# A change to a kernel

A Trainium2 kernel in raw Bass. Each change is traced through the code before it is run; then its result is given, and at the end why.

## The inputs

From the reference program:

~~~python
D_MODEL = 2048
BATCH = 1
SEQ = 512
DEPTH = 1
D_MIX = D_MODEL
NSA_HEADS = 8
NSA_KV_HEADS = 2
NSA_GROUP = NSA_HEADS // NSA_KV_HEADS
NSA_HEAD_DIM = 128
NSA_WIDTH = NSA_HEADS * NSA_HEAD_DIM
NSA_KV_WIDTH = NSA_KV_HEADS * NSA_HEAD_DIM
CMP_BLOCK = 32
CMP_STRIDE = 16
SLC_BLOCK = 64
SLC_TOP_N = 16
WINDOW = 512
SLC_QBLK = 64
WIN_QBLK = 128
RWKV_WIDTH = D_MIX - NSA_WIDTH
RWKV_HEAD_DIM = 64
RWKV_HEADS = RWKV_WIDTH // RWKV_HEAD_DIM
DECAY_LORA = 64
AAA_LORA = 64
SHIFT_COLS = 3 * RWKV_WIDTH + DECAY_LORA + AAA_LORA
NUM_BUCKETS = 32
MAX_DISTANCE = 1024
NORM_EPS = 1e-6
RWKV_GN_EPS = 64e-5
COL_Q = NSA_WIDTH
COL_KV = 6 * NSA_KV_WIDTH
COL_GATE = 3 * NSA_HEADS
COL_ZA = NSA_WIDTH
COL_ZB = RWKV_WIDTH
IN_COLS = COL_Q + COL_KV + COL_GATE + COL_ZA + SHIFT_COLS + COL_ZB
DEPTH_2 = 2
CHUNK = 64
Q_BLOCK = 128
N_MIXERS = 2
EPS = 1e-6
A_HEADS = 16
A_NOPE = 128
A_ROPE = 64
A_QK = A_NOPE + A_ROPE
A_V = 128
A_Q_LORA = 512
A_KV_LORA = 512
A_WIDTH = A_HEADS * A_V
def setup_inputs(seed=0):
    out = dict(first_inputs(seed))
    for name, value in second_inputs(seed + 1).items():
        if name != "x":
            out[name + "_2"] = value
    return out
def setup_inputs(seed=0):
    import zlib
    import numpy as np
    out = dict(_drawn_inputs(seed))
    spreads = {}
    factors = {'cmp_pos_k': 8.0,
     'rwkv_ln_b': 3.672,
     'a_norm_2': 8.0,
     'a_q_norm_2': 8.0,
     'a_kv_norm_2': 8.0,
     'a_q_gain_2': 8.0,
     'a_k_gain_2': 8.0,
     'b_norm_2': 4.89,
     'b_q_gain_2': 8.0,
     'b_k_gain_2': 8.0,
     'b_lambda_q2_2': 36.07,
     'b_lambda_k2_2': 9.693,
     'b_subln_2': 178.058,
     'b_lambda_q1_2': 2.824,
     'b_lambda_k1_2': 5.071}
    for name, (base, spread) in spreads.items():
        noise = np.random.default_rng([zlib.crc32(name.encode()), seed]).standard_normal(out[name].shape)
        drawn = base * np.exp(spread * noise) if base else spread * noise
        out[name] = __import__('jax').numpy.asarray(drawn.astype(out[name].dtype))
    for name, factor in factors.items():
        out[name] = (out[name] * factor).astype(out[name].dtype)
    return out
~~~

## The kernel

This version passes the check below. Parts that the changes do not touch are left out, as marked.

~~~python
from contextlib import ExitStack, contextmanager
import numpy as np
import concourse.bass as bass
from concourse import mybir
F32 = mybir.dt.float32
F32R = mybir.dt.float32r
I32 = mybir.dt.int32
ALU = mybir.AluOpType
ACT = mybir.ActivationFunctionType
AX = mybir.AxisListType.X
P = 128
T = 512
TB = T // P
D = 2048
KT = D // P
# ... lines 16 to 22 left out
NPAIR = RW // P
# ... lines 24 to 47 left out
    at, out = 0, {}
# ... lines 49 to 57 left out
        at, w = cols[name]
# ... lines 59 to 101 left out
        at = base
# ... lines 103 to 120 left out
class Kernel:
# ... lines 122 to 124 left out
        at = [aligned(nc)]
# ... lines 126 to 133 left out
        self.XHT, self.XLT = ([x[:, c, :] for c in range(KT)] for x in (self.XH, self.XL))
# ... lines 135 to 141 left out
        at = aligned(nc)
# ... lines 143 to 145 left out
        at = aligned(nc)
# ... lines 147 to 172 left out
    def sem(self, name):
        if self.scoped is None:
            return self.ctx.enter_context(self.nc.semaphore(name))
        self.scoped.append(self.nc.alloc_semaphore(name=name))
# ... lines 177 to 185 left out
        at, n = self.cc[name]
# ... lines 187 to 190 left out
        at, out = 0, []
# ... lines 192 to 200 left out
def param_parts(d):
# ... lines 202 to 206 left out
    for b, table in ((0, ROWS0), (1, ROWS1)):
        at = 0
        for name, n in table:
            if name in ("q_gain", "k_gain"):
                src = d[f"a_{name}_2"]
                parts = [(0, 0, src[0:1, 0:P]), (1, 0, src[0:1, P:192]), (1, 64, src[0:1, P:192])]
            elif name == "lam":
                parts = [(i, 0, d[x][0:1, :]) for i, x in enumerate(
                    ("b_lambda_q1_2", "b_lambda_k1_2", "b_lambda_q2_2", "b_lambda_k2_2"))]
            elif name in ("pos_k", "pos_v"):
                parts = [(0, 0, d["cmp_" + name][0, :, :])]
            else:
                v = d[plain[name]]
                v = v[0, :, :].rearrange("h n -> (h n)") if name == "r_k" else v[0, :]
                parts = [(0, 0, v.rearrange("(r c) -> r c", c=P))]
# ... lines 222 to 224 left out
def start(k, st, res_out):
    nc, d, B, C = k.nc, k.d, k.PSB, k.c
    _, xa, tm, dg, ra, cols = k.arena(8 * T, TB * D, 4 * T, TB * P, 2 * P, 16)
# ... lines 228 to 235 left out
    parts = param_parts(d)
# ... lines 237 to 254 left out
    with nc.Block() as block:
        @block.sync
        def _(sp):
            split = k.cc["bones"][0]
            sp.dma_start(k.C[:, 0:split], d["consts"][:, 0:split]).then_inc(small, 16)
# ... lines 260 to 268 left out
            sp.dma_start(k.C[:, split:], d["consts"][:, split:]).then_inc(c_in, 16)
# ... lines 270 to 282 left out
        def _(pe):
# ... lines 284 to 302 left out
            st.pair(pe, (0, 1), PAIR, k.XHT, k.XLT, 0, True, False, ready)
            st.pair(pe, (2, 3), PAIR, k.XHT, k.XLT, 8, False, True, ready)
            pe.wait_ge(r_in, 16 * (len(parts) - 1))
# ... lines 306 to 379 left out
class Stream:
    def __init__(self, k, tag):
# ... lines 382 to 384 left out
        self.s_high, self.s_low, self.s_used = (k.sem(f"{tag}_w_{x}") for x in ("high", "low", "used"))
# ... lines 386 to 388 left out
    def add(self, w, c0, k0, nk, width=P):
        return self.pieces(nk, [(w[k0 * P:(k0 + nk) * P, c0:c0 + width], width)])
    def pieces(self, nk, parts):
        n = len(self.units)
        self.filled[n % 4] += 16 * len(parts)
        self.units.append((parts, nk, sum(width for _, width in parts), self.filled[n % 4]))
        return n
    def used(self, eng, n):
        if n in self.by:
            self.by[n](eng)
        else:
            eng.wait_ge(self.s_used, sum(1 for m in range(n + 1) if m not in self.by))
    def shaped(self, ring, n):
        _, nk, width, _ = self.units[n]
        return ring[n % 4][:, 0:nk * width].rearrange("p (k n) -> p k n", n=width)
# ... lines 404 to 408 left out
        at = 0
# ... lines 410 to 419 left out
    def split_low(self, dve, n):
        if n >= len(self.units):
# ... lines 422 to 440 stand in the diff
        mm = self.nc.tensor.matmul
        for n in units:
            pe.wait_ge(self.s_low, n + 1)
        for c in range(nk):
            ready(k0 + c)
            for n, bank in zip(units, banks):
                wh, wl = self.shaped(self.high, n)[:, c, :], self.shaped(self.low, n)[:, c, :]
                mm(bank[:, :], wh, xh[k0 + c], start=(start and c == 0), stop=False)
                mm(bank[:, :], wh, xl[k0 + c], start=False, stop=False)
                last = mm(bank[:, :], wl, xh[k0 + c], start=False, stop=(stop and c == nk - 1))
                if c == nk - 1:
                    last.then_inc(self.s_used, 1)
    def features(self, pe, n, out, at, xh, xl, k0):
        nk = self.units[n][1]
# ... lines 455 to 457 left out
        for c in range(nk):
            wh, wl = high[:, c, at:at + P], low[:, c, at:at + P]
            mm(out, wh, xh[k0 + c], start=(c == 0), stop=False)
            mm(out, wh, xl[k0 + c], start=False, stop=False)
            last = mm(out, wl, xh[k0 + c], start=False, stop=(c == nk - 1))
        return last
    def tokens(self, pe, n, bank, blocks, xh, xl, k0, start=True, stop=True):
        _, nk, width, _ = self.units[n]
# ... lines 466 to 468 left out
        for j, tb in enumerate(blocks):
            out, t = bank[:, j * width:(j + 1) * width], slice(tb * P, (tb + 1) * P)
            for c in range(nk):
                mm(out, xh[k0 + c][:, t], high[:, c, :], start=(start and j == 0 and c == 0), stop=False)
                mm(out, xl[k0 + c][:, t], high[:, c, :], start=False, stop=False)
                last = mm(out, xh[k0 + c][:, t], low[:, c, :], start=False, stop=(stop and j == len(blocks) - 1 and c == nk - 1))
        return last
def layer1_tiles(st, w):
# ... lines 477 to 486 left out
    for h in range(NH):
        if h + 1 < NH:
            order.append(("query", Q0 + h + 1, (h + 1) * P))
        order.append(("za", ZA0 + h, c_za + h * P))
        order += feats[2 * h:2 * h + 2]
    first = len(order)
# ... lines 493 to 495 left out
        for _, _, c0 in order[0:2]:
# ... lines 497 to 500 left out
    return order, first
class Room:
    def __init__(self, k, at):
        self.at = [0, 0, at]
# ... lines 505 to 518 left out
def nsa(k, st, tiles, ntile, res_out):
    nc, d = k.nc, k.d
    B, C = k.PSB, k.c
# ... lines 522 to 532 left out
    Z, EV, S = room.tiles(2), room.tiles(2), room.tiles(3)
# ... lines 534 to 546 left out
    FBK = (6, 7)
# ... lines 548 to 551 left out
    h_mm, c_c, s_s, hb, o_mm, o_c = (k.sem("cmp_" + x) for x in ("hidden", "const", "sigmoid", "silu", "out", "copied"))
# ... lines 553 to 574 left out
    def last_unit(n):
        return max(unit_at(m) for m in range(n + 1) if unit_at(m) is not None)
    with nc.Block() as block:
        @block.sync
        def _(sp):
            extra = {}
            def later(u, f):
                extra.setdefault(u, []).append(f)
# ... lines 583 to 595 left out
            def store(t):
                sp.wait_ge(evac_d, t + 1)
                j = features.index(t) % 2
                sp.dma_start(k.PROJ[tiles[t][1], :, :], EV[:, j, :]).then_inc(ev_out[j], 16)
# ... lines 600 to 654 left out
        def _(pe):
            mm = nc.tensor.matmul
            def unit(u):
                t = u // 2
                if u % 2 == 0 and t >= 2:
                    pe.wait_ge(evac_d, t - 1)
                st.matmuls(pe, u, B[FBK[t % 2]], k.XHT, k.XLT, 8 * (u % 2), u % 2 == 0, u % 2 == 1)
# ... lines 662 to 762 left out
        def _(act):
# ... lines 764 to 769 left out
            def sigmoid(t):
                kind, c, _ = tiles[t]
                act.wait_ge(st.s_used, 2 * t + 2)
                bank = B[FBK[t % 2]]
                if kind == "gates":
                    A(TM[0:NGATE, :], bank[0:NGATE, :], ACT.Sigmoid).then_inc(a_sig, 1)
                    return
                h = c - ZA0
                if h >= 2:
                    act.wait_ge(s_out, h - 1)
                A(Z[:, h % 2, :], bank[:, :], ACT.Sigmoid).then_inc(a_sig, 1)
# ... lines 781 to 828 left out
        def _(dve):
            V = nc.vector
            TTn, STT, TS = V.tensor_tensor, V.scalar_tensor_tensor, V.tensor_scalar
            def evac(t):
                kind, c, _ = tiles[t]
                dve.wait_ge(st.s_used, 2 * t + 2)
                bank = B[FBK[t % 2]][:, :]
                if kind == "cmp":
                    out = KV[t // 2][:, t % 2, :]
                elif kind == "keys":
                    out = KK[:, (c - KS0) // 4, c % 2, :]
                elif kind == "values":
                    n = 2 * ((c - VS0) // 4) + c % 2
                    if n >= 2:
                        dve.wait_ge(v_t, n - 1)
                    out = EV[:, n % 2, :]
                elif kind == "query":
                    h = c - Q0
                    if h >= 2:
                        dve.wait_ge(s_mm, NI * (h - 1))
                    elif h == 0:
                        dve.wait_ge(h_mm, 2)
                    out = Q[:, h % 2, :]
                elif kind == "feature":
                    m = features.index(t)
                    if m >= 2:
                        dve.wait_ge(ev_out[m % 2], 16 * (m // 2))
                    else:
                        dve.wait_ge(v_t, 4)
                    out = EV[:, m % 2, :]
                else:
                    dve.wait_ge(a_sig, sigmoids.index(t) + 1)
                    if kind == "gates":
                        V.tensor_copy(TM[0:NGATE, :], TM[0:NGATE, :]).then_inc(evac_d, 1)
                    else:
                        z = Z[:, (c - ZA0) % 2, :]
                        TTn(z, bank, z, ALU.mult).then_inc(evac_d, 1)
                    return
                V.tensor_copy(out, bank).then_inc(evac_d, 1)
# ... lines 868 to 940 left out
            for t in range(SET):
                evac(t)
# ... lines 943 to 945 left out
                for f in after.get(t, ()):
# ... lines 947 to 950 left out
            for n in range(NALL):
# ... lines 952 to 955 left out
                if u is not None and n:
                    st.split_low(dve, u + 3)
                if t is not None:
                    evac(t)
# ... lines 960 to 965 left out
class Marks:
    def __init__(self, k, tag, **order):
# ... lines 968 to 970 left out
        self.next = dict.fromkeys(order, 0)
    def wait(self, eng, i, *steps):
        for s in steps if i >= 0 else ():
            e, name = s.split(".")
# ... lines 975 to 979 left out
def rwkv(k, st, tiles, first, OU):
# ... lines 981 to 1005 left out
    TT = take(2 * T).rearrange("p (h j c f) -> p h j c f", h=2, j=2, f=CH)
# ... lines 1007 to 1011 left out
    EV = room.tiles(2)
    NL = len(LEVELS)
    C, B = k.c, k.PSB
# ... lines 1015 to 1023 left out
    S = Marks(k, "rwkvs",
              pool=[f"lot{l}" for l in levels],
              pe=[f"{x}{h}{l}" for l in levels[:-1] for x in "xt" for h in halves] + ["uv"] + [f"{x}{h}{NL - 1}" for x in "xt" for h in halves] + ["pt0", "pt1", "gt", "h", "y", "q"] + [f"s{c}" for c in range(1, NCH - 1)] + ["yf"],
              act=[f"xc{h}{l}" for l in levels for h in halves] + ["uvc", "ptc0", "ptc1"],
              dve=[f"{x}{h}{l}" for l in levels[:-1] for h in halves for x in ("ta", "tb")] + [f"tb{h}{NL - 1}" for h in halves] + ["gti0", "gti1", "hb0", "hb1"] + [f"su{c}" for c in range(1, 4)] + ["qt0", "qt1"] + [f"su{c}" for c in range(4, NCH - 1)])
    E = Marks(k, "rwkvy", pe=["cen", "var", "vt"], act=["yy0", "yy", "sqy", "yc", "vsqrt", "vb", "xh"], dve=["ve", "vrec", "yn", "yb", "yz", "xl"])
# ... lines 1030 to 1032 left out
    evac_d, a_sig, o_spill, x_back = (k.sem("rwkv_" + x) for x in ("evacuated", "sigmoid", "spilled", "x_back"))
    xa_back = [k.sem(f"rwkv_xa_back{j}") for j in range(2)]
    FBK = 4
    KEPT = 3
    NT = [2, 2, 2, 2, 2, 2, 1, 0]
    PRE = 4
    NU = 2 * len(tiles)
    W0 = NU
    OUTB = out_banks(k)
    assert first + PRE + sum(NT) == len(tiles)
    where = {c: t for t, (_, c, _) in enumerate(tiles)}
    sigmoids = [t for t in range(first, len(tiles)) if tiles[t][0] == "zb"]
    def root_bank(i):
        return B[6] if i + 2 < NPAIR else B[7]
    def unit(i, j):
# ... lines 1048 to 1053 stand in the diff
    def blk(b):
        return slice(b * P, (b + 1) * P)
# ... lines 1056 to 1067 left out
    with nc.Block() as block:
        @block.sync
        def _(sp):
            def load(i):
                N.wait(sp, i - 1, "pe.bs", "dve.wc")
                for c0 in (R0, K0, V0):
                    if where[c0 + i] >= first:
# ... lines 1075 to 1079 left out
            def gate(i):
                E.wait(sp, i - 1, "dve.xl")
# ... lines 1082 to 1088 left out
            def store(t):
                sp.wait_ge(evac_d, t - first + 1)
                m = (t - first) % 2
                sp.dma_start(k.PROJ[tiles[t][1], :, :], EV[:, m, :]).then_inc(s_store[m], 16)
            def spill(i):
                E.wait(sp, i, "dve.xl")
                for x, buf in enumerate((SQ, Z)):
                    sp.dma_start(k.MIXD[x][NPAIR + i, :, :], buf).then_inc(o_spill, 16)
            for u in range(2 * first, 2 * (first + PRE)):
                st.load(sp, u + 4)
                if u % 2 == 0 and u > 2 * first:
                    store(u // 2 - 1)
            store(first + PRE - 1)
            for i in range(NPAIR):
                if i + 1 < NPAIR:
                    load(i + 1)
# ... lines 1105 to 1120 stand in the diff
                    back(1, 0, 4, xa_back[0])
                    S.wait(sp, i, "pe.y")
                    back(0, 4, NPAIR, xa_back[1])
                    S.wait(sp, i, "pe.s4")
                    back(1, 4, NPAIR, xa_back[1])
# ... lines 1126 to 1134 left out
            for m in range(2):
                sp.wait_ge(s_store[m], 16 * ((len(tiles) - first + 1 - m) // 2))
        @block.gpsimd
        def _(pool):
            for i in range(NPAIR):
                for l in levels:
                    if l == 1:
                        G.wait(pool, i, "act.gf0", "act.gf1")
                        S.wait(pool, i - 1, f"pe.x1{NL - 1}")
                    elif l > 2:
                        S.wait(pool, i, f"pe.x1{l - 2}")
                    S.did(nc.gpsimd.tensor_tensor(LOT[l % 2], GF, lev(l + 1), ALU.mult), "pool", f"lot{l}")
        @block.tensor
        def _(pe):
# ... lines 1149 to 1154 left out
            def crossed(cs, f):
                for c2 in cs:
                    for p, e in ((0, 0), (1, 1), (0, 1), (1, 0)):
# ... lines 1158 to 1174 stand in the diff
                    elif n == 1:
# ... lines 1176 to 1182 stand in the diff
                    pe.wait_ge(evac_d, j // 2)
                st.matmuls(pe, u, B[FBK], k.XHT, k.XLT, 8 * (u % 2), u % 2 == 0, u % 2 == 1)
# ... lines 1185 to 1209 left out
            def token_major(i, x, bank, src, ready, free):
                N.wait(pe, i, ready, free)
                for c2 in range(TB):
                    last = nc.tensor.transpose(B[bank][:, blk(c2)], src[:, blk(c2)], C("ident"))
# ... lines 1214 to 1226 left out
            def gram(i, j):
# ... lines 1228 to 1232 left out
                for c2 in (2 * j, 2 * j + 1):
                    for n in range(2):
                        last = []
                        for p, e in ((0, 0), (1, 1), (1, 0), (0, 1)):
                            c, at = 2 * c2 + p, 4 * CH * (c2 % 2) + 2 * CH * n
                            last.append(mm(B[2 + e][rows(p), at:at + 2 * CH], (SQN, LW)[n][rows(e), tok(c)], AR[rows(e), :, tok(c)], start=True, stop=True))
# ... lines 1239 to 1277 left out
            def solved(i):
# ... lines 1279 to 1312 left out
            def from_state(i):
# ... lines 1314 to 1318 left out
                S.did(last, "pe", "yf")
            def centred(i):
                E.wait(pe, i, "act.yy")
                if i + 1 < NPAIR:
                    N.wait(pe, i + 1, "dve.bon")
                else:
                    S.wait(pe, i, "act.uvc")
                    E.wait(pe, i - 1, "dve.yn")
                E.did(mm(B[7][:, :], C("cen"), Y, start=True, stop=True), "pe", "cen")
            def variances(i):
                E.wait(pe, i, "act.sqy")
                for b in range(TB):
                    last = mm(B[5][:, 2 * b:2 * b + 2], SQ[:, blk(b)], C("cmask"), start=True, stop=True)
                E.did(last, "pe", "var")
            def out_roots(i):
                E.wait(pe, i, "act.vb")
                if i + 2 < NPAIR:
                    N.wait(pe, i + 2, "dve.nmax")
                elif i + 1 < NPAIR:
                    S.wait(pe, i + 1, "act.uvc")
                E.wait(pe, i - 1, "dve.yn")
# ... lines 1340 to 1345 stand in the diff
            ahead(2)
            key_sums(0)
            ahead(3)
            key_roots(0)
            ahead(4)
# ... lines 1351 to 1353 left out
            ahead(5)
# ... lines 1355 to 1358 left out
            gram(0, 1)
            ahead(6)
# ... lines 1361 to 1377 stand in the diff
                        centred(i - 1)
                    if l == 2 and more:
                        decays(i + 1, 0)
                        decays(i + 1, 1)
                    if l == 3 and tail:
                        variances(i - 1)
# ... lines 1384 to 1395 stand in the diff
                if more:
                    values_turned(i + 1)
                state(i, 2)
# ... lines 1399 to 1405 stand in the diff
                state(i, 5)
                if more:
# ... lines 1408 to 1411 left out
                    bonus_sums(i + 1)
                from_state(i)
# ... lines 1414 to 1427 stand in the diff
            act.wait_ge(w_m, 2)
            A(TW[0:64, :], TW[0:64, :], ACT.Tanh).then_inc(w_t, 1)
# ... lines 1430 to 1438 left out
            def split(i, j):
                if unit(i, j) is not None:
                    st.split_high(act, unit(i, j) + 3)
            def sigmoid(t):
                if t is None or tiles[t][0] != "zb":
                    return
                m = t - first
                act.wait_ge(st.s_used, 2 * t + 2)
                if m >= 2:
                    act.wait_ge(s_store[m % 2], 16 * (m // 2))
                A(EV[:, m % 2, :], B[FBK][:, :], ACT.Sigmoid).then_inc(a_sig, 1)
# ... lines 1450 to 1478 left out
            def out_copy(i):
                S.wait(act, i, "pe.yf")
                E.wait(act, i - 1, "act.xh", "dve.xl")
                for p in halves:
                    E.did(A(odd(Y, p), odd(out_bank(i, p)[:, :], p), ACT.Copy), "act", ("yy0", "yy")[p])
            def out_squares(i):
                E.wait(act, i, "pe.cen")
# ... lines 1486 to 1493 left out
            def out_spread(i):
                E.wait(act, i, "dve.vrec", "pe.var")
                E.did(A(VB.rearrange("p (b e f) -> p b e f", b=TB, e=2), wide(RQ[:, 2, :, :]), ACT.Copy), "act", "vb")
            def high(i):
# ... lines 1498 to 1501 left out
                else:
                    act.wait_ge(st.s_used, NU)
                    x = k.XH[:, i + NPAIR, :]
                E.did(A(x, Y, ACT.Copy), "act", "xh")
            def ahead(j):
                st.split_high(act, 2 * first + j + 3)
            ahead(0)
            ahead(1)
            gates(0, 0)
            squares(0)
            ahead(2)
# ... lines 1513 to 1515 left out
            ahead(3)
            exps(0)
            token_major(0, V_, "V")
            ahead(4)
            token_major(0, B_, "B")
            ahead(5)
# ... lines 1522 to 1524 left out
            ahead(6)
            ahead(7)
            sigmoid(first + 3)
            for i in range(NPAIR):
                more, tail = i + 1 < NPAIR, i > 0
                for l in levels:
                    for h in halves:
                        S.wait(act, i, f"pe.x{h}{l}")
                        if l == 1:
                            S.wait(act, i - 1, f"pe.t{h}{NL - 1}")
                        S.did(A(X[:, HC * h:HC * h + HC, :], B[h][:, 0:HC * CH].rearrange("p (c f) -> p c f", f=CH), ACT.Copy), "act", f"xc{h}{l}")
                    if l == 1 and tail:
                        out_copy(i - 1)
                    if l in (1, 2, 4):
                        split(i, l // 2)
                    if l == 2 and not more:
                        st.split_high(act, W0 + 3)
                    if l == 2 and tail:
                        out_squares(i - 1)
# ... lines 1544 to 1550 stand in the diff
                S.wait(act, i, "pe.uv")
                S.wait(act, i - 1, "pe.pt1")
                S.did(A(TOK[:, 0, :, :], B[7][:, :].rearrange("p (c f) -> p c f", f=CH), ACT.Copy), "act", "uvc")
# ... lines 1554 to 1567 left out
                split(i, 3)
                if more:
                    token_major(i + 1, V_, "V")
                if tail:
# ... lines 1572 to 1581 stand in the diff
            out_root(i)
            out_spread(i)
# ... lines 1584 to 1587 left out
        def _(dve):
# ... lines 1589 to 1673 left out
            def second_side(i):
# ... lines 1675 to 1679 left out
                full = TT.rearrange("p h j c f -> p (h j c) f")
                G.did(TTn(full, full, eye(2 * NCH), ALU.add), "dve", "t0b")
# ... lines 1682 to 1692 left out
            def bare_states(i):
                S.wait(dve, i, "pe.h")
                S.wait(dve, i - 1, "pe.yf")
# ... lines 1696 to 1707 left out
            def out_means(i):
                E.wait(dve, i, "pe.var")
# ... lines 1710 to 1723 left out
            def low(i):
                E.wait(dve, i, "act.xh")
                hi, lo = (SQ, r32(Z)) if i < NPAIR - KEPT else (f32(k.XH[:, i + NPAIR, :]), k.XL[:, i + NPAIR, :])
                E.did(TTn(lo, Y, hi, ALU.subtract), "dve", "xl")
            def split(i, j):
                if unit(i, j) is not None:
                    st.split_low(dve, unit(i, j) + 3)
            def evac(t):
                if t is None:
                    return
                m = t - first
                dve.wait_ge(st.s_used, 2 * t + 2)
                ev, bank = EV[:, m % 2, :], B[FBK][:, :]
                if tiles[t][0] == "zb":
                    dve.wait_ge(a_sig, sigmoids.index(t) + 1)
                    TTn(ev, bank, ev, ALU.mult).then_inc(evac_d, 1)
                else:
                    if m >= 2:
                        dve.wait_ge(s_store[m % 2], 16 * (m // 2))
                    V.tensor_copy(ev, bank).then_inc(evac_d, 1)
            def ahead(j):
                st.split_low(dve, 2 * first + j + 3)
            ahead(0)
            zero(0)
            mixed(0, 0)
            evac(first)
            mixed(0, 1)
            ahead(1)
            mixed(0, 2)
            ahead(2)
            key_means(0)
            key_recip(0)
            ahead(3)
            scan(0)
            evac(first + 1)
            unit_keys(0)
# ... lines 1760 to 1768 stand in the diff
            evac(first + 2)
            put_bonus(0)
# ... lines 1771 to 1774 left out
            ahead(6)
            ahead(7)
            evac(first + 3)
            for i in range(NPAIR):
                more, tail = i + 1 < NPAIR, i > 0
                for l in levels:
# ... lines 1781 to 1783 left out
                    if more and l == 5:
                        key_means(i + 1)
                    level(i, 1, l)
                    if l == 1 and tail:
                        split(i - 1, 3)
                    if l in (1, 2, 4):
                        split(i, l // 2)
# ... lines 1791 to 1797 stand in the diff
                        out_means(i - 1)
                if tail:
# ... lines 1800 to 1827 left out
                    queries(i + 1)
                state(i, 5)
# ... lines 1830 to 1836 stand in the diff
                    grams(i + 1, 1)
                    second_side(i + 1)
# ... lines 1839 to 1841 left out
                if not more:
                    split(i, 3)
# ... lines 1844 to 1915 left out
def mixed_out(k, st, OU, angles):
# ... lines 1917 to 1919 left out
    OUTB = out_banks(k)
    W0 = OU[0, 0]
# ... lines 1922 to 1925 left out
    def ahead(n):
        a = OU[n - 1, 1] + 4 if n else W0 + 6
        return range(a, OU[n, 1] + 4)
    with nc.Block() as block:
        @block.sync
        def _(sp):
            angles.load(sp)
            sp.dma_start(k.RES[:, :, :], k.RESD.rearrange("c p t -> p c t")).then_inc(x_in, 16)
            for u in range(W0 + 8, OU[KT - 1, 1] + 5):
# ... lines 1935 to 1937 left out
        def _(pe):
            for n in range(KT):
                if n >= 4:
                    pe.wait_ge(m_evac, n - 3)
                    st.matmuls(pe, OU[n, 0], OUTB[n % 4], k.XHT, k.XLT, 0, True, False)
                st.matmuls(pe, OU[n, 1], OUTB[n % 4], k.XHT, k.XLT, 8, False, True)
# ... lines 1944 to 1956 left out
        def _(act):
            for n in range(KT):
                for u in ahead(n):
# ... lines 1960 to 1971 left out
            st.split_high(act, OU[KT - 1, 1] + 4)
# ... lines 1973 to 1982 left out
        def _(dve):
            nc.vector.memset(EPSC, EPS).then_inc(m_eps, 1)
            for n in range(KT):
# ... lines 1986 to 1988 left out
                nc.vector.tensor_copy(Y[:, n, :], OUTB[n % 4][:, :]).then_inc(m_evac, 1)
# ... lines 1990 to 2007 left out
def latent_units(st, w, wq, wkv, w_out):
    KU, QRU, QNU, VU, OU, AU = {}, {}, {}, {}, {}, {}
# ... lines 2010 to 2014 left out
        OU[n, h] = st.add(w_out, n * P, 8 * (1 - h), 8)
# ... lines 2016 to 2040 left out
def latent(k, st, units, res_out):
    nc, d = k.nc, k.d
    B, C = k.PSB, k.c
# ... lines 2044 to 2084 left out
    AU, KU, QRU, QNU, VU, OU = units
# ... lines 2086 to 2097 left out
        st.by[KU[i]] = lambda eng, i=i: N.wait(eng, i, "pe.k1")
        st.by[QRU[i]] = lambda eng, i=i: N.wait(eng, i, "pe.qr")
        st.by[QNU[i]] = lambda eng, i=i: N.wait(eng, i, "pe.qn1")
        st.by[VU[i]] = lambda eng, i=i: V_.wait(eng, i, "pe.b")
# ... lines 2102 to 2126 left out
    with nc.Block() as block:
        @block.sync
        def _(sp):
# ... lines 2130 to 2151 left out
            def residual(n):
                if n >= 6:
                    sp.wait_ge(rt_out[n % 6], 16 * (n // 6))
                    sp.wait_ge(o_lo, n - 5)
                elif n == 2:
                    S.wait(sp, NP - 1, "dve.b31")
                sp.dma_start(RT[n % 6], k.RESD[n, :, :]).then_inc(rt_in[n % 6], 16)
            def store(n):
                sp.wait_ge(o_evac, n + 1)
                sp.dma_start(k.RESD[n, :, :], RT[n % 6]).then_inc(rt_out[n % 6], 16)
# ... lines 2162 to 2325 left out
            def tile(t):
                if t >= 4:
                    pe.wait_ge(a_evac, t - 3 if t < 6 else t - 1)
                for h in halves:
                    st.matmuls(pe, AU[t, h], bank_of(t), k.XHT, k.XLT, 8 * h, h == 0, h == 1)
# ... lines 2331 to 2402 left out
        def _(act):
# ... lines 2404 to 2415 left out
            def key_high(i, e):
                N.wait(act, i, f"dve.kg{e}")
                S.wait(act, i - 1, "pe.s3")
# ... lines 2419 to 2431 left out
            def rotary_key_high(i):
                N.wait(act, i, "dve.kr1")
                S.wait(act, i - 1, "pe.s3")
                N.did(A(KRH, KRF, ACT.Copy), "act", "krh")
            def rotary_high(i):
                W.wait(act, i, "dve.qa")
                S.wait(act, i - 1, "pe.s3")
# ... lines 2439 to 2480 left out
            def sigmoid(t):
                g = t - KPE_TILE - 1
                act.wait_ge(a_evac, t + 1)
                if g >= 2:
                    act.wait_ge(a_gate, g - 1)
                A(SG[g % 2], GT[:, g % 2, :], ACT.Sigmoid).then_inc(a_sig, 1)
# ... lines 2487 to 2494 left out
            def square_and_high(n):
                act.wait_ge(h_add, n + 1)
                A(k.XHT[n], k.RES[:, n, :], ACT.Copy, scale=k.prm("a_norm", n)).then_inc(h_hi, 1)
# ... lines 2498 to 2578 left out
        def _(pool):
            Pt = nc.gpsimd.tensor_tensor
            for i in range(NP):
                for e in heads:
                    N.wait(pool, i, f"act.kh{e}")
                    S.wait(pool, i - 1, "pe.s3")
# ... lines 2585 to 2597 left out
        def _(dve):
# ... lines 2599 to 2606 left out
            def query_copy(i, e):
                N.wait(dve, i, f"pe.qn{e}")
                S.wait(dve, i - 1, "pe.s3")
# ... lines 2610 to 2687 left out
            def out_evac(n):
                st.used(dve, OU[n, 0])
# ... lines 2690 to 2694 left out
            def evac(t):
                g = t - KPE_TILE - 1
                st.used(dve, AU[t, 1])
                if g >= 2:
                    dve.wait_ge(ev_out[g % 2], 16 * (g // 2))
                out = RAW[:, t, :] if g < -1 else KPR if g < 0 else GT[:, g % 2, :]
                TTn(out, bank_of(t)[:, :], RSA, ALU.mult).then_inc(a_evac, 1)
# ... lines 2702 to 2705 left out
            def residual(n):
                STT(out=Y[:, n, :], in0=Y[:, n, :], scalar=k.prm("post_g", n), in1=OB[:, :], op0=ALU.mult, op1=ALU.mult).then_inc(h_y, 1)
            def residual_add(n):
                dve.wait_ge(h_y, n + 1)
                TTn(k.RES[:, n, :], k.RES[:, n, :], Y[:, n, :], ALU.add).then_inc(h_add, 1)
            def residual_low(n):
                dve.wait_ge(h_hi, n + 1)
                STT(out=k.XLT[n], in0=k.RES[:, n, :], scalar=k.prm("a_norm", n), in1=f32(k.XHT[n]), op0=ALU.mult, op1=ALU.subtract).then_inc(h_lo, 1)
# ... lines 2714 to 2745 left out
            after = {6: [lambda: normed(0)], 7: [lambda: split_behind(0)], 10: [lambda: normed(1), rotary_key_gain], 11: [lambda: split_behind(1)], 12: [rotary_key],
                     13: [lambda: key_copy(0, 0), lambda: key_copy(0, 1), lambda: st.split_low(dve, KU[0] + 3)], 14: [lambda: key_means(0), lambda: key_diagonals(0)],
                     15: [lambda: keys(0), lambda: st.split_low(dve, QRU[0] + 3), lambda: rotary_gain(0), lambda: query_copy(0, 0), lambda: st.split_low(dve, QNU[0] + 3)],
# ... lines 2749 to 2764 stand in the diff
            st.split_low(dve, AU[3, 0])
            row_norm()
            dve.wait_ge(res_out, 64)
            for t in range(2, AT):
                for h in halves:
                    st.split_low(dve, AU[t, h] + 3)
                if t == 2:
                    evac(0)
                    evac(1)
                if t > KPE_TILE + 1:
                    gated(t - 1)
                evac(t)
                for f in after.get(t, ()):
# ... lines 2778 to 2824 left out
            for n in range(KT):
                for u in range(last, OU[n, 0] + 4):
                    st.split_low(dve, u)
                last = max(last, OU[n, 0] + 4)
# ... lines 2829 to 2848 left out
def layer3(k, st, units, carry):
    nc, d = k.nc, k.d
    B, C = k.PSB, k.c
# ... lines 2852 to 2854 left out
    U0, OU = units
# ... lines 2856 to 2859 left out
    o.append(0)
# ... lines 2861 to 2900 left out
    v_bias, v_max, v_nmax, v_rec, v_pa, v_prob, v_evac, v_rqr, v_rqx, v_dg, v_key, v_osr, v_o, v_oz, v_lo, v_lam, v_gate, v_rs = (s("d_dve_" + x) for x in (
        "biased", "max", "scaled_max", "recips", "first", "probs", "evacuated", "q_recip", "q_factor", "diag", "keys", "out_recip", "out", "out_gated", "out_low", "lambda", "gated", "norm"))
    a_kroot, a_exp, a_pt, a_sq, a_root, a_rs, a_sig, a_os, a_oroot, a_hi, a_lam, a_oc = (s("d_act_" + x) for x in (
        "key_roots", "exps", "pt", "squares", "roots", "norm", "sigmoid", "out_squares", "out_root", "out_high", "lambda", "out_copied"))
# ... lines 2905 to 2927 left out
    with nc.Block() as block:
        @block.sync
        def _(sp):
# ... lines 2931 to 2953 left out
            def store(n):
                sp.wait_ge(a_oc, n + 1)
                sp.dma_start(d["out"][0, :, n * P:(n + 1) * P].rearrange("(b p) c -> p b c", p=P), OC[n % 2]).then_inc(o_done[n % 2], 16)
# ... lines 2957 to 2972 left out
        def _(pe):
            mm = nc.tensor.matmul
            def tile(p, i):
                t = 8 * p + i
                if t >= 2:
                    pe.wait_ge(v_evac, t - 1)
                for h in HALF if t else (1,):
                    st.matmuls(pe, U0 + 2 * t + h, FB[t % 2], XH, XL, 8 * h, h == 0, h == 1)
# ... lines 2981 to 3046 left out
            def value_unit(p, u):
# ... lines 3048 to 3053 left out
                if u < 3:
                    last.then_inc(st.s_used, 1)
# ... lines 3056 to 3167 left out
        def _(act):
# ... lines 3169 to 3217 left out
            def sigmoid(p, j):
                act.wait_ge(v_evac, evacs(p, 6 + j))
                if p:
                    act.wait_ge(v_gate, 2 * p + j - 1)
                Ac(SG[:, j, :], Z[p % 2][:, j, :], ACT.Sigmoid).then_inc(a_sig, 1)
# ... lines 3223 to 3338 left out
        def _(dve):
# ... lines 3340 to 3378 left out
            def evac(p, i):
                c = i % 2
                if i in (4, 5):
                    dve.wait_ge(p_v, 2 * p + c + 1)
                    if p >= 2:
                        dve.wait_ge(p_values, 2 * (p - 1))
                    high, low = (v[p % 2][c] for v in (VTH, VTL))
                    for j in HALF:
                        b = 2 * c + j
                        TS(high[:, j, :], FB[c][:, 2 * P * j:2 * P * j + 2 * P], RC[:, b:b + 1], None, ALU.mult).then_inc(v_vhi, 1)
                    for j in HALF:
                        b = 2 * c + j
                        dve.wait_ge(v_vhi, 4 * p + b + 1)
                        last = STT(out=low[:, j, :], in0=FB[c][:, 2 * P * j:2 * P * j + 2 * P], scalar=RC[:, b:b + 1], in1=f32(high[:, j, :]), op0=ALU.mult, op1=ALU.subtract)
                    last.then_inc(v_evac, 1)
                    return
                st.used(dve, U0 + 2 * (8 * p + i) + 1)
                if i < 4:
                    if p:
                        dve.wait_ge((v_qlo, v_klo)[i // 2], 2 * p)
                    out = (QF, KF)[i // 2][:, c, :]
                else:
                    out = Z[p % 2][:, c, :]
                TTn(out, FB[c][:, :], RB, ALU.mult).then_inc(v_evac, 1)
# ... lines 3403 to 3585 left out
def layers(k, dram, stop):
    st = Stream(k, "w")
    tiles, first = layer1_tiles(st, dram["w_in"][0, :, :])
# ... lines 3589 to 3611 left out
def kernel(**inputs):
# ... lines 3613 to 3618 left out
    dram = {n: nc.dram_tensor(n, a.shape, mybir.dt.from_np(a.dtype), kind="ExternalInput").ap() for n, a in arrays.items()}
    dram["out"] = nc.dram_tensor("out", (1, T, D), F32, kind="ExternalOutput").ap()
# ... lines 3621 to 3623 left out
~~~

## The check

Each version is built for the chip and then run in the instruction-level simulator with its race detector on. The run must end, and the outputs must be finite and agree with the reference within bounds. A version can fail by a data race, a semaphore race, a deadlock, NaN or inf, wrong values, a read of memory that it has not written, or a refusal by the build. The simulator fills memory that was never written with NaN and refuses most reads of bytes that still belong to an earlier tile.

## Change 1, to the kernel above

~~~diff
--- before.py
+++ after.py
@@ -422,19 +422,19 @@
             return
         dve.wait_ge(self.s_high, n + 1)
         self.nc.vector.tensor_tensor(self.shaped(self.low, n), self.shaped(self.raw, n), f32(self.shaped(self.high, n)), ALU.subtract).then_inc(self.s_low, 1)
-    def matmuls(self, pe, n, bank, xh, xl, k0, start, stop, part=None):
+    def matmuls(self, pe, n, bank, xh, xl, k0, start, stop, part=None, parts=2):
         _, nk, width, _ = self.units[n]
-        if part != 1:
+        if part in (None, 0):
             pe.wait_ge(self.s_low, n + 1)
         mm = self.nc.tensor.matmul
         out = bank[0:width, :]
         high, low = self.shaped(self.high, n), self.shaped(self.low, n)
-        for c in range(nk) if part is None else range(nk // 2 * part, nk // 2 * part + nk // 2):
+        for c in range(nk) if part is None else range(nk // parts * part, nk // parts * (part + 1)):
             wh, wl = high[:, c, :], low[:, c, :]
             mm(out, wh, xh[k0 + c], start=(start and c == 0), stop=False)
             mm(out, wh, xl[k0 + c], start=False, stop=False)
             last = mm(out, wl, xh[k0 + c], start=False, stop=(stop and c == nk - 1))
-        if part != 0:
+        if part in (None, parts - 1):
             last.then_inc(self.s_used, 1)
     def pair(self, pe, units, banks, xh, xl, k0, start, stop, ready):
         nk = self.units[units[0]][1]
@@ -1048,6 +1048,10 @@
         return 2 * (first + PRE + sum(NT[:i])) + j if j < 2 * NT[i] else None
     def tile(i, j):
         return first + PRE + sum(NT[:i]) + j if j < NT[i] else None
+    def early(i):
+        return tile(i, 0) if NT[i] == 2 else None
+    def late(i):
+        return tile(i, NT[i] - 1) if NT[i] else None
     def stored(eng, t):
         m = t - first
         eng.wait_ge(s_store[m % 2], 16 * (m // 2) + 16)
@@ -1105,16 +1109,16 @@
                 for j in range(4):
                     if unit(i, j) is not None:
                         st.load(sp, unit(i, j) + 4)
-                    if j == 0 and i and tile(i - 1, 1) is not None:
-                        store(tile(i - 1, 1))
+                    if j == 0 and i and late(i - 1) is not None:
+                        store(late(i - 1))
                     if j == 1 and 2 <= i < NPAIR - KEPT + 2:
                         spill(i - 2)
-                    if j == 2 and tile(i, 0) is not None:
-                        store(tile(i, 0))
+                    if j == 2 and early(i) is not None:
+                        store(early(i))
                     if j == 3 and i:
                         gate(i - 1)
                 if i == NPAIR - 2:
-                    sp.wait_ge(st.s_used, NU)
+                    sp.wait_ge(st.s_used, NU - 1)
                     sp.wait_ge(o_spill, 32 * (NPAIR - KEPT))
                     back(0, 0, 4, xa_back[0])
                     S.wait(sp, i, "pe.pt1")
@@ -1158,17 +1162,17 @@
                         last = f(c2, e, p)
                 return last
             def piece(i, j):
-                u = unit(i, j // 2)
+                u = unit(i, j // 4)
                 if u is None:
                     return
                 t = u // 2
-                if u % 2 == 0 and j % 2 == 0 and t > first:
+                if u % 2 == 0 and j % 4 == 0 and t > first:
                     pe.wait_ge(evac_d, t - first)
-                st.matmuls(pe, u, B[FBK], k.XHT, k.XLT, 8 * (u % 2), u % 2 == 0, u % 2 == 1, j % 2)
-            def out_half(n, part):
+                st.matmuls(pe, u, B[FBK], k.XHT, k.XLT, 8 * (u % 2), u % 2 == 0, u % 2 == 1, j % 4, 4)
+            def out_piece(n, part):
                 i = NPAIR - 1
-                if n == 0:
-                    pe.wait_ge(xa_back[part], 32)
+                if n == 0 and part % 2 == 0:
+                    pe.wait_ge(xa_back[part // 2], 32)
                 if part == 0:
                     if n == 0:
                         pe.wait_ge(evac_d, len(tiles) - first)
@@ -1176,7 +1180,13 @@
                         E.wait(pe, i - 1, "act.yy")
                     else:
                         S.wait(pe, i, "dve.qt1")
-                st.matmuls(pe, OU[n, 0], OUTB[n], k.XHT, k.XLT, 0, True, False, part)
+                st.matmuls(pe, OU[n, 0], OUTB[n], k.XHT, k.XLT, 0, True, False, part, 4)
+            def fill(i, at):
+                for j in PIECES[i].get(at, ()):
+                    if i + 1 < NPAIR:
+                        piece(i, j)
+                    else:
+                        out_piece(j // 4, j % 4)
             def ahead(j):
                 u = 2 * first + j
                 if j % 2 == 0 and j:
@@ -1340,6 +1350,11 @@
                 for b in range(TB):
                     last = nc.tensor.transpose(root_bank(i)[:, blk(b)], VB[:, blk(b)], C("ident"))
                 E.did(last, "pe", "vt")
+            full = {"start": (0, 1, 2, 3), "x2": (4, 5), "x3": (6, 7), "x4": (8, 9), "x5": (10, 11), "solved": (12, 13), "s3": (14, 15)}
+            PIECES = [dict(full) for _ in range(NPAIR - 2)]
+            PIECES[0].update(start=(), x1=(0, 1, 2, 3))
+            PIECES.append({"start": (0, 1, 2), "t3": (3,), "t4": (4,), "t5": (5,), "solved": (6, 7)})
+            PIECES.append({"start": (0, 1, 2), "t2": (3,), "t4": (4,), "t5": (5,), "solved": (6,), "s3": (7,), "yf": (8,), "cen": (9, 10), "var": (11, 12), "roots": (13, 14, 15)})
             ahead(1)
             decays(0, 0)
             decays(0, 1)
@@ -1361,17 +1376,12 @@
             ahead(7)
             for i in range(NPAIR):
                 more, tail = i + 1 < NPAIR, i > 0
-                piece(i, 0)
-                piece(i, 1)
-                if not more:
-                    out_half(0, 0)
+                fill(i, "start")
                 for l in levels:
                     products(i, l)
-                    if l > 1:
-                        piece(i, l)
-                    if not more and l in (2, 4):
-                        out_half(l // 2 - 1, 2 - l // 2)
+                    fill(i, f"x{l}")
                     sums(i, l)
+                    fill(i, f"t{l}")
                     if l == 4:
                         value_scores(i)
                     if l == 1 and tail:
@@ -1384,12 +1394,13 @@
                     if l == 4 and more:
                         key_sums(i + 1)
                 solved(i)
-                piece(i, 6)
+                fill(i, "solved")
                 if more:
                     key_roots(i + 1)
                 if tail:
                     out_roots(i - 1)
                 increments(i)
+                fill(i, "h")
                 outputs(i)
                 queries_solved(i)
                 state(i, 1)
@@ -1399,7 +1410,7 @@
                 if more:
                     bs_turned(i + 1)
                 state(i, 3)
-                piece(i, 7)
+                fill(i, "s3")
                 state(i, 4)
                 if more:
                     ks_turned(i + 1)
@@ -1414,14 +1425,14 @@
                 if more:
                     lower(i + 1)
                     gram(i + 1, 1)
-            out_half(1, 1)
-            centred(NPAIR - 1)
-            out_half(2, 0)
-            variances(NPAIR - 1)
-            out_half(2, 1)
-            out_roots(NPAIR - 1)
-            for part in range(2):
-                out_half(3, part)
+            i = NPAIR - 1
+            fill(i, "yf")
+            centred(i)
+            fill(i, "cen")
+            variances(i)
+            fill(i, "var")
+            out_roots(i)
+            fill(i, "roots")
         @block.scalar
         def _(act):
             A = nc.scalar.activation
@@ -1544,7 +1555,7 @@
                     if l == 3 and more:
                         gates(i + 1, 0)
                     if l == 3:
-                        sigmoid(tile(i, 0))
+                        sigmoid(early(i))
                     if l == 4 and more:
                         squares(i + 1)
                         gates(i + 1, 1)
@@ -1572,10 +1583,11 @@
                     high(i - 1)
                 if more:
                     token_major(i + 1, B_, "B")
+                sigmoid(late(i))
+                if more:
                     token_major(i + 1, K_, "K")
                     token_major(i + 1, A_, "A")
                     turned_lower(i + 1)
-                sigmoid(tile(i, 1))
             i = NPAIR - 1
             out_copy(i)
             out_squares(i)
@@ -1760,9 +1772,9 @@
             rates(0)
             decayed_rates(0)
             scaled_keys(0)
-            ahead(4)
             decayed_keys(0)
             removals(0)
+            ahead(4)
             ahead(5)
             queries(0)
             bonus(0)
@@ -1791,7 +1803,7 @@
                     if l == 2 and not more:
                         st.split_low(dve, W0 + 3)
                     if l == 3:
-                        evac(tile(i, 0))
+                        evac(early(i))
                     if more and l in (2, 3, 4):
                         mixed(i + 1, l - 2)
                     if tail and l == 4:
@@ -1830,7 +1842,7 @@
                 if more:
                     bonus(i + 1)
                 state(i, 6)
-                evac(tile(i, 1))
+                evac(late(i))
                 if more:
                     grams(i + 1, 0)
                     first_level(i + 1)
@@ -2749,16 +2761,14 @@
                      16: [lambda: rotary_turn(0), lambda: query_copy(0, 1)], 17: [lambda: query_factors(0)]}
             TTn(GK, k.prm("k_gain", 0), k.prm("q_gain", 0), ALU.mult).then_inc(gk, 1)
             residual(0)
+            residual_add(0)
             residual(1)
-            residual_add(0)
-            residual(2)
             residual_add(1)
             for n in range(KT):
-                if n + 3 < KT:
-                    residual(n + 3)
+                residual_low(n)
                 if n + 2 < KT:
+                    residual(n + 2)
                     residual_add(n + 2)
-                residual_low(n)
                 if n == 13:
                     for h in halves:
                         st.split_low(dve, AU[2, h])
~~~

### Trace

1. The diff, in order.
 - `Stream.matmuls`: a unit may be cut into `parts`; the `s_low` wait goes on part 0 and the `s_used` increment on part `parts - 1`.
 - `early`/`late`: name a pair's tiles for stores, `sigmoid` and `evac` (bank `FBK`=4, `EV`, `s_store`, `evac_d`, `a_sig`).
 - SP: the wait before `back` falls from `s_used` NU to NU - 1.
 - PE: `piece` becomes quarters, `out_half` becomes `out_piece`, and `fill` and `PIECES` place them; the last pair's tail is rewritten.
 - ACT: `sigmoid(late(i))` moves between two `token_major` calls.
 - DVE: `evac(early/late)`; `ahead(4)` moves behind `removals(0)`.
 - `latent` DVE: the `residual` / `residual_add` / `residual_low` order changes.

2. Stream quarters. With nk = 8 and parts = 4, part p covers chunks 2p and 2p+1. `start` falls on c == 0 in part 0, and `stop` on c == 7 in part 3, which also increments. With `part=None` both membership tests hold, so the callers that pass no `part` keep `range(nk)`, one wait and one increment.

3. Unit numbers. NPAIR = 1024/128 = 8 and sum(NT) = 13, so len(tiles) = first + 17 and NU = 2·first + 34. Pair 0 has units 2·first+8 to +11. Pair 3 starts at 2·first+20. Pair 6 has NT = 1, so unit(6,0) = 2·(first+16) = NU-2, unit(6,1) = NU-1 and unit(6,2) is None. Pair 7 has none, and W0 = NU.

4. `early`/`late` indices. For pairs 0 to 5, early has m = 4+2i and late has m = 5+2i, as before. For pair 6, early is None and late is m = 16, parity 0. Its EV slot waits for `s_store[0]` ≥ 128, which is eight stores, m = 0 to 14. SP stores m = 14 in pair 5 at j == 2. The tile m = 16 is stored at i = 7, j = 0. Every tile is evacuated and stored once.

5. Do regular pairs complete units before the splits need them? The rings are four deep (`ring[n % 4]`), so splitting unit n into `high` overwrites unit n-4. ACT calls `split_high(act, unit(i, j) + 3)` for j = 0, 1, 2 at levels 1, 2, 4. For pair 3, level 2 splits unit(3,1)+3, whose predecessor in the slot is unit(3,0). PE finishes that at "start" with pieces 0 to 3. Level 4 needs unit(3,1), finished at "x3"; `split(i, 3)` needs unit(3,2), finished at "x5". For pair 0 the first unit moves to "x1", ahead of `sums(0, 1)`, and level 2 comes later. These places hold.

6. The same for pair 6, whose plan is `{"start": (0, 1, 2), "t3": (3,), "t4": (4,), "t5": (5,), "solved": (6, 7)}`. Pieces 0 to 3 are unit NU-2, and only piece 3 (part 3) runs `last.then_inc(self.s_used, 1)`. So `s_used` reaches NU-1 only at "t3", which `fill(i, f"t{l}")` places after `sums(i, 3)`. Previously both halves of NU-2 ran at the start of the pair.

7. What does ACT need before that? In pair 6 at level 2 it makes its `xc{h}2` copies, and then `if l in (1, 2, 4): split(i, l // 2)` gives split(6, 1). unit(6,1) = NU-1 is not None, so it calls `split_high(act, NU + 2)`. The slot (NU+2) % 4 holds unit NU-2. Overwriting it needs `used(NU - 2)`, that is `s_used` ≥ NU-1 (the `by` entries printed belong to latent units, which are later). The body of `split_high` is left out, but the slot rule and the helper `used` leave that condition either there or on a load it waits for. Omitting it would let ACT overwrite weights that piece 3 still reads.

8. Can PE reach "t3" while ACT stands there? `products(6, 3)` can run: `xc{h}2` precedes the split in ACT's order, and DVE's `level(i, 1, 2)` precedes its own level-2 split. Then comes `sums(6, 3)`. Its body is left out, but ACT's wait at level 1 for `pe.t{h}{NL - 1}` of the previous pair, before writing `X`, shows that the sums read `X`. The `X` of level 3 is written by ACT and marked `xc{h}3`, in the iteration after the level-2 split. The Trainium skill's page "PSUM — Partial Sum Buffer" says the ScalarE queue is strict FIFO, so the copy cannot pass the blocked split.

9. The cycle: ACT at `split_high(NU + 2)` waits for `s_used` ≥ NU-1. PE gives that in piece 3, behind `sums(6, 3)`, which waits for `act.xc03`/`xc13`. ACT issues those behind the split. DVE also stands at `split_low(NU + 2)` with `dve.wait_ge(self.s_high, n + 1)`. No other engine executes matmuls or increments `s_used` here. Timing does not matter, since the cycle is in program order.

10. SP's lowered wait, as a question: does `back` overwrite something still read? The printed calls are over ranges 0:4 and 4:NPAIR, so chunks 0 to 7 by their arguments (body left out). At `s_used` ≥ NU-1 only unit NU-1 remains, with k0 = 8, reading chunks 8 to 15. `high(5)` writes chunk 13 behind `act.wait_ge(st.s_used, NU)`. No overlap shows.

11. Output pieces. n = 0 waits for `xa_back[0]` at part 0 (chunks 0 to 3) and `xa_back[1]` at part 2 (chunks 4 to 7), each at 32, two transfers. Piece 8 (n = 2, part 0) now precedes `centred`, hence precedes its `act.yy` wait. Whether OUTB[2] is one of pair 7's out banks lies in `out_banks` and `out_bank`, both left out; the explicit `S.wait(pe, i, "dve.qt1")` suggests a bank freed by the queries. It comes after pair 6 in any case.

12. ACT's `sigmoid(late(i))` between B and K: PE's last piece at "s3" precedes `state(i, 4)` and `ks_turned`, so `s_used` comes without K. `ahead(4)` on DVE is only delayed, by two calls; PE reaches `ahead(4)` after `key_roots(0)`. Whether `decayed_keys` or `removals` needs a PE result behind that cannot be read from the printed lines.

13. `latent` residuals: before the loop come residual 0, add 0, residual 1, add 1. Trip n then runs low n, residual n+2, add n+2. At n = 0 the wait `h_y` ≥ 3 in add 2 follows residual 2; at n = 13, residual 15 and add 15 run; n = 14 and 15 only run low. `residual_low(n)` waits for `h_hi` ≥ n+1, and ACT needs `h_add` ≥ n+1, given by add n before it. The order closes.

14. Weighing: the pair-6 cycle is certain on every schedule and is met before pair 7 or the latent layer. The unseen parts are only the ring-reuse wait and the sums' wait, both forced by the data they protect. The forecast is that the kernel stops in `rwkv`, pair 6, between levels 2 and 3, with ACT, DVE and PE blocked.

Verdict before the run: it deadlocks (chance of passing: 5 in 100).

### Result

The version deadlocked.

~~~text
DeadlockException: Deadlock detected!
simulate(): machine quiescent with 8 timeline(s) still parked — deadlock:
  Core 0: PE waits for ACT, ACT waits for PE.
  Core 0: PE is stuck at I-11285 (EventSemaphore, just before kernel.py:1206): rwkvy_act (Sem119) is 37 and must be >= 39. ACT I-13037 (Activation, kernel.py:1500) would add 1, but comes 2 instructions after I-13033, where ACT is stuck; 18 more instructions would add to it.
  Core 0: ACT is stuck at I-13033 (Activation, kernel.py:419): w_w_used (Sem106) is 122 and must be >= 123. PE I-11348 (Matmult, kernel.py:436) would add 1, but comes 59 instructions after I-11285, where PE is stuck; 267 more instructions would add to it.
  Core 0: DVE is stuck at I-14284 (TensorTensor, kernel.py:424): w_w_high (Sem104) is 126 and must be >= 127. ACT I-13033 (Activation, kernel.py:419) would add 1, but ACT is stuck at it; 303 more instructions would add to it.
  Core 0: PL is stuck at I-6774 (TensorTensor, kernel.py:1150): rwkvs_pe (Sem115) is 212 and must be >= 214. PE I-11296 (Matmult, kernel.py:1269) would add 1, but comes 10 instructions after I-11285, where PE is stuck; 59 more instructions would add to it.
  Core 0: SP is stuck at I-6666 (EventSemaphore, just before kernel.py:1092): w_w_used (Sem106) is 122 and must be >= 123. PE I-11348 (Matmult, kernel.py:436) would add 1, but comes 59 instructions after I-11285, where PE is stuck; 267 more instructions would add to it.
~~~

## Trying a fix

Steps 6 to 9 found it: ACT's `w_w_used` 122 needs 123, NU-1, from piece 3 at "t3". PE stops earlier: `rwkvy_act` 39 = 5·7+4 is pair 5's `yc`, likely awaited in `decays(7, 1)`. Piece 3 must precede that call, hence "t2".

~~~diff
--- before.py
+++ after.py
@@ -1354,5 +1354,5 @@
             PIECES = [dict(full) for _ in range(NPAIR - 2)]
             PIECES[0].update(start=(), x1=(0, 1, 2, 3))
-            PIECES.append({"start": (0, 1, 2), "t3": (3,), "t4": (4,), "t5": (5,), "solved": (6, 7)})
+            PIECES.append({"start": (0, 1, 2), "t2": (3,), "t4": (4,), "t5": (5,), "solved": (6, 7)})
             PIECES.append({"start": (0, 1, 2), "t2": (3,), "t4": (4,), "t5": (5,), "solved": (6,), "s3": (7,), "yf": (8,), "cen": (9, 10), "var": (11, 12), "roots": (13, 14, 15)})
             ahead(1)
~~~

At "t2" PE needs the level-2 copies, which ACT issues before its split. Piece 3 then raises `s_used` to 123 ahead of `decays(7, 0)`, so ACT reaches `out_squares(5)`, and SP's wait for NU-1 passes. Piece order and counts stay. The remaining risk is hidden later: bank reuse by piece 8 before `centred`, the earlier `back`, and pair 7's splits rest partly on left-out lines. Chance of passing: 82 in 100.

The patched version passed the check.

The run confirms that "t2" ends the stall: the patched version passed, though it was not run on a chip. It cures the fault. It gives up the filler at "t3" of pair 6. "Piece 3 must precede that call" is too strong: moving unit 126's split behind piece 3, on ACT and DVE alike, is another place to mend. That the wait sits in `decays(7, 1)` is a guess at left-out lines; the pass does not identify it.

## Why change 1 failed

The rule comes from the code: unit n shares ring slot `n % 4` with unit n-4, so splitting n has to wait until PE has finished n-4. The increment for a unit comes only with its last quarter, so that quarter has to stand, in PE's order, ahead of every wait for a mark that ACT or DVE gives behind its split into that slot.

In the kernel before change 1 both halves of the unit ran at the pair's start, so the increment depended on nothing behind the level-2 split. The cycle lies in program order and semaphore waits, so a chip would hang too (not run).

The trace in hindsight. The forecast was right. Steps 6 and 7 decided it: `s_used` reaches NU-1 only at "t3", while ACT's level-2 split needs it. The message confirms this, and DVE's place in step 9.

Step 8's "`products(6, 3)` can run" is false: PE stops before it, on a mark of pair 5. Step 9's closing edge, "behind `sums(6, 3)`, which waits for `act.xc03`/`xc13`", is therefore not the wait that PE stands at. It is pair 5's `yc`. The message places the mark before it, the 38th, two instructions behind ACT's split, so `yc`, the 39th, is behind the split too. That it comes from `out_squares(5)` is inferred from the order of the marks.

Step 14 is false where it says that the unseen parts are only the ring-reuse wait and the sums' wait: the wait at which PE stands, just before line 1206, is also in left-out lines.

Step 7's reuse wait and step 8's reads of `X` rested on left-out lines; the first is confirmed. The doubts of steps 10 and 11 were not settled by the failing run, which stops in pair 6. Step 12's doubt about `ahead(4)` concerns the code before pair 0, which that run passed without a stall. The patched version leaves those lines unchanged and passes, so they raise no fault in the check, though no run tested them alone.

To carry over. When matmul work of a ring-buffered unit is spread to later points, find the new place of its `s_used` increment and compare it with where each engine splits the next unit of that slot. Then check every mark that ACT or DVE gives behind that split against PE's waits before the increment, in the short-plan pairs above all.
